# A change to a kernel

A Trainium2 kernel in Tile for eight cores. Each change is traced through the code before it is run; then its result is given, and at the end why.

## The inputs

From the reference program:

~~~python
D_MODEL = 1024
BATCH = 1
SEQ = 512
DEPTH = 1
CONV_WIDTH = 1024
CONV_K = 3
MLSTM_HEADS = 8
MLSTM_DQK = 128
MLSTM_DV = 128
MLSTM_CHUNK = 64
MLSTM_QK_W = MLSTM_HEADS * MLSTM_DQK
MLSTM_V_W = MLSTM_HEADS * MLSTM_DV
RMS_EPS = 1e-6
N_BRANCHES = 2
N_EXPERTS = 64
N_GROUPS = 8
TOPK_GROUPS = 4
GROUP_SCORE_TOPK = 2
TOP_K = 8
D_EXPERT = 256
D_SHARED = 256
ROUTED_SCALE = 2.5
PLE_DIM = 256
ALPHA = (2 * DEPTH) ** 0.25
BETA = (8 * DEPTH) ** -0.25
LN_EPS = 1e-5
IN_WIDTH = 3 * CONV_WIDTH + 2 * MLSTM_QK_W + 2 * MLSTM_V_W + 2 * MLSTM_HEADS + N_BRANCHES * D_MODEL
kernel_name = 'hybrid_conv_mlstm_moe_deepnorm'
_drawn_inputs = setup_float32
def setup_float32(seed: int = 0) -> dict:
    key = jax.random.key(0)
    ks = jax.random.split(key, 32)
    def nrm(k, shape, scale):
        return jax.random.normal(k, shape, jnp.float32) * scale
    H = MLSTM_HEADS
    return {
        'x': nrm(ks[0], (BATCH, SEQ, D_MODEL), 1.0),
        'p': nrm(ks[1], (DEPTH, BATCH, SEQ, PLE_DIM), 1.0),
        'w_in': nrm(ks[2], (DEPTH, D_MODEL, IN_WIDTH), D_MODEL ** -0.5),
        'conv_w': nrm(ks[3], (DEPTH, CONV_K, CONV_WIDTH), CONV_K ** -0.5),
        'b_igate': nrm(ks[4], (DEPTH, H), 0.1),
        'b_fgate': jnp.linspace(3.0, 6.0, H, dtype=jnp.float32)[None, :] + nrm(ks[5], (DEPTH, H), 0.1),
        'mlstm_norm_g': 1.0 + nrm(ks[6], (DEPTH, MLSTM_V_W), 0.02),
        'w_branch_a': nrm(ks[7], (DEPTH, CONV_WIDTH, D_MODEL), BETA * CONV_WIDTH ** -0.5),
        'w_branch_b': nrm(ks[8], (DEPTH, MLSTM_V_W, D_MODEL), BETA * MLSTM_V_W ** -0.5),
        'w_out': nrm(ks[9], (DEPTH, D_MODEL, D_MODEL), BETA * D_MODEL ** -0.5),
        'ln1_g': 1.0 + nrm(ks[10], (DEPTH, D_MODEL), 0.02),
        'ln1_b': nrm(ks[11], (DEPTH, D_MODEL), 0.02),
        'w_router': nrm(ks[12], (DEPTH, D_MODEL, N_EXPERTS), D_MODEL ** -0.5),
        'router_bias': nrm(ks[13], (DEPTH, N_EXPERTS), 0.01),
        'w_exp_gate': nrm(ks[14], (DEPTH, N_EXPERTS, D_MODEL, D_EXPERT), D_MODEL ** -0.5),
        'w_exp_up': nrm(ks[15], (DEPTH, N_EXPERTS, D_MODEL, D_EXPERT), D_MODEL ** -0.5),
        'w_exp_down': nrm(ks[16], (DEPTH, N_EXPERTS, D_EXPERT, D_MODEL), BETA * D_EXPERT ** -0.5),
        'w_sh_gate': nrm(ks[17], (DEPTH, D_MODEL, D_SHARED), D_MODEL ** -0.5),
        'w_sh_up': nrm(ks[18], (DEPTH, D_MODEL, D_SHARED), D_MODEL ** -0.5),
        'w_sh_down': nrm(ks[19], (DEPTH, D_SHARED, D_MODEL), BETA * D_SHARED ** -0.5),
        'w_ple_gate': nrm(ks[20], (DEPTH, D_MODEL, D_MODEL), D_MODEL ** -0.5),
        'w_ple_proj': nrm(ks[21], (DEPTH, PLE_DIM, D_MODEL), BETA * PLE_DIM ** -0.5),
        'ln2_g': 1.0 + nrm(ks[22], (DEPTH, D_MODEL), 0.02),
        'ln2_b': nrm(ks[23], (DEPTH, D_MODEL), 0.02),
    }
def setup_float32(seed=0):
    import zlib
    import numpy as np
    out = dict(_drawn_inputs(seed))
    spreads = {}
    factors = {'b_igate': 64.0, 'mlstm_norm_g': 4.488, 'ln2_g': 7.997, 'ln2_b': 8.225}
    for name, (base, spread) in spreads.items():
        noise = np.random.default_rng([zlib.crc32(name.encode()), seed]).standard_normal(out[name].shape)
        drawn = base * np.exp(spread * noise) if base else spread * noise
        out[name] = __import__('jax').numpy.asarray(drawn.astype(out[name].dtype))
    for name, factor in factors.items():
        out[name] = (out[name] * factor).astype(out[name].dtype)
    return out
def setup_inputs():
    return {k: jnp.asarray(v).astype(jnp.bfloat16) for k, v in setup_float32(0).items()}
~~~

## The kernel

This version passes the check below. Parts that the changes do not touch are left out, as marked.

~~~python
from concourse import mybir
import concourse.bass as bass
from concourse.libnrt import CoreAddress, get_dma_mask_from_physical, logical_to_physical_core_id
ACT = mybir.ActivationFunctionType
ALU = mybir.AluOpType
BF = mybir.dt.bfloat16
F32 = mybir.dt.float32
ALPHA = 2.0 ** 0.25
N_CORES = 8
CAP = 32
LIMIT = CAP
WINDOW = 4000
WOUT_TOP, BEFORE_MX, BEFORE_X1, AFTER_X1 = 7, 2, 7, 3
def input_shard_spec():
    sh = ("core_a", "core_b", "hbm")
    return {
        "conv_w": (None, None, sh),
        "b_igate": (None, sh),
        "b_fgate": (None, sh),
        "mlstm_norm_g": (None, sh),
        "w_branch_a": (None, None, sh),
        "w_branch_b": (None, None, sh),
# ... lines 23 to 31 left out
def kernel(tc, ins, outs):
    nc = tc.nc
    out = outs[0]
    G = [list(range(N_CORES))]
    pid = nc.sync.partition_id()
    vpid = nc.vector.partition_id()
    def sync_dep(later, earlier, why):
        tc.add_manual_dep(
            later.ins,
            earlier.ins.name,
            mybir.DependencyInfo(mybir.DependencyClass.Sync, mybir.DependencyReason.DATA),
            reason=why,
        )
    with tc.sbuf_pool(name="sb", bufs=1) as sb, tc.psum_pool(name="ps", bufs=8) as psp, tc.manual_schedule():
        def ps(shape, dt=F32, name="ps"):
            return psp.tile(shape, dt, name=name, tag="ps")
        pools = {"cur": sb}
        def P(shape, dt, name, tag=None):
            return sb.tile(shape, dt, name=name, tag=tag or name)
        mixctx = tc.sbuf_pool(name="mix", bufs=1)
        pools["cur"] = mixctx.__enter__()
        def T(shape, dt, name, tag=None, bufs=None):
            kw = {"bufs": bufs} if bufs else {}
            return pools["cur"].tile(shape, dt, name=name, tag=tag or name, **kw)
# ... lines 56 to 62 left out
        Q, K, O, CI, CO, CV, M0, M1, V = range(9)
        col = {CI: 0, CO: 1024, CV: 2048, Q: 3072, K: 4096, V: 5120, O: 6144, M0: 7184, M1: 8208}
        def load_win(b):
            nc.sync.dma_start(
                out=wvg[:, :, 0:128] if b == V else win[:, b],
                in_=ins["w_in"][0, :, bass.ds(pid * 128 + col[b], 128)].rearrange("(k p) c -> p k c", p=128),
            )
# ... lines 70 to 90 left out
        lnp = {}
        def load_ln(nm):
            lnp[nm] = P([128, 512], BF, nm)
            for f in range(2):
                load(lnp[nm][64 * f:64 * f + 64, :], ins[nm][0, 512 * f:512 * f + 512].partition_broadcast(64))
        chain = []
        behind, pending = [], []
        window = [WINDOW]
        def load(out, in_, ns=120):
            d = nc.sync.dma_start(out=out, in_=in_)
            if pending:
                sync_dep(d, pending.pop(), "leave the queue to the exchange")
            total = ns
            for before, ns_before in reversed(chain):
                if total + ns_before > window[0]:
                    sync_dep(d, before, "keep few loads in flight")
                    break
                total += ns_before
            chain.append((d, ns))
# ... lines 110 to 113 left out
        wout = P([128, 8, 1024], BF, "wout", tag="big16")
        def load_wout(qs):
            for q in qs:
                load(wout[:, q], ins["w_out"][0, 128 * q:128 * q + 128], 790)
# ... lines 118 to 132 left out
        wpg = P([128, 8, 128], BF, "wpg")
        wsgu = P([128, 2, 8, 32], BF, "wsgu")
# ... lines 135 to 139 left out
        for e in range(8):
            for dst, src in ((wg, "w_exp_gate"), (wu, "w_exp_up"), (wd, "w_exp_down")):
                for h in range(2):
                    if dst is wd:
                        todo.append((wd[:, e, h], ins[src][0, e, 128 * h:128 * h + 128]))
                    else:
                        todo.append((dst[:, e, 4 * h:4 * h + 4], ins[src][0, e].rearrange("(p k) c -> p k c", k=8)[:, 4 * h:4 * h + 4]))
        def load_experts(n):
            for _ in range(min(n, len(todo))):
                d, src = todo.pop(0)
                load(d, src, 790)
        marks = P([1, 8], F32, "marks")
        def mark(after=None):
            behind.append(after or nc.gpsimd.memset(marks[:, len(behind) % 8:len(behind) % 8 + 1], 0.0))
            pending.append(behind[-1])
        ident = P([128, 128], BF, "ident")
        identf = P([128, 128], F32, "identf")
# ... lines 157 to 165 left out
        warm_in = P([128, 512], BF, "warm_in")
# ... lines 167 to 186 left out
        nc.vector.scalar_tensor_tensor(out=alphaI[:, 1, :], in0=identf[:], scalar=ALPHA, in1=alphaI[:, 0, :], op0=ALU.mult, op1=ALU.subtract)
        def warm(n, cols=512):
            p = ps([128, 512], name="warm")
            for _ in range(n):
                nc.tensor.matmul(out=p[:, 0:cols], lhsT=ident[:], rhs=warm_in[:, 0:cols], start=True, stop=True)
        warm(5)
        def bcast(dst, src, stream=0, **kw):
            with tc.collective(replica_groups=G, shared_outs=[dst], sems=1, stream=stream) as cc:
                inc = cc.remote_dma_broadcast_einops(dst, src, remote_sem=cc.sems[0], **kw)
                cc.wait_inc(cc.sems[0], inc, acquire=[dst])
        xT = T([128, 8, 512], BF, "xT", tag="b8b")
        bgf = T([128, 2], F32, "bgf")
# ... lines 199 to 236 left out
        po = ps([128, 4, 128])
        def zo(i):
            for k in range(8):
                nc.tensor.matmul(out=po[:, i, :], lhsT=xT[:, k, 128 * i:128 * i + 128], rhs=win[:, O, k, :], start=(k == 0), stop=(k == 7))
# ... lines 241 to 257 left out
        nc.scalar.copy(ogt[:], po[:])
        def zT(b):
            p = ps([128, 512])
            for k in range(8):
                nc.tensor.matmul(out=p[:], lhsT=win[:, b, k, :], rhs=xT[:, k, :], start=(k == 0), stop=(k == 7))
            return p
# ... lines 264 to 267 left out
        D = []
# ... lines 269 to 287 left out
        pco = ps([128, 512])
        def part(p, b, ks):
            for k in ks:
                nc.tensor.matmul(out=p[:], lhsT=win[:, b, k, :], rhs=xT[:, k, :], start=(k == 0), stop=(k == 7))
        part(pco, CO, range(0, 4))
        W = []
        for i in range(4):
            pS = ps([128, 512 - 128 * i])
            nc.tensor.matmul(out=pS[:], lhsT=kT[:, 128 * i:128 * i + 128], rhs=qT[:, 128 * i:512], start=True, stop=True)
            Wi = T([128, 512 - 128 * i], BF, f"W{i}")
            nc.vector.tensor_tensor(out=Wi[:], in0=pS[:], in1=D[i][:], op=ALU.mult)
            W.append(Wi)
        pMt = ps([128, 4])
        for i in range(4):
            nc.tensor.matmul(out=pMt[:, i:i + 1], lhsT=Mr[:, 128 * i:128 * i + 128], rhs=onesf[0:1, 0:1], start=True, stop=True)
        enm = T([128, 4], F32, "enm")
        nc.vector.tensor_tensor(out=enm[:], in0=pMt[:], in1=Fc[:], op=ALU.add)
        nc.scalar.activation(enm[:], enm[:], ACT.Exp, scale=-1.0)
        part(pco, CO, range(4, 8))
        nc.gpsimd.tensor_scalar(out=ogt[:], in0=ogt[:], scalar1=1.0, scalar2=None, op0=ALU.add)
        nc.gpsimd.tensor_tensor(out=ogt[:], in0=ogt[:], in1=ng2[:].unsqueeze(1).to_broadcast([128, 4, 128]), op=ALU.mult)
        pnd = [ps([128, 2, 129]), ps([128, 2, 129])]
# ... lines 310 to 316 left out
        gt1 = T([128, 512], BF, "gt1")
        inc = ccb.remote_dma_broadcast_einops(yaA[:], yaT[:], remote_sem=ccb.sems[0], repeat="R (p k) f -> S (R p) k f", sizes={"k": 8})
        ccb.wait_inc(ccb.sems[0], inc, acquire=[yaA[:]])
        mark()
        load_wout(range(WOUT_TOP, 8))
# ... lines 322 to 329 left out
        for j in range(4):
            nc.scalar.activation(junk[:], pnd[j // 2][:, j % 2, 0:128], ACT.Square, scale=128.0 ** -0.5, accum_out=ssq[:, j:j + 1])
        nc.vector.tensor_tensor(out=den[:], in0=den[:], in1=enm[:], op=ALU.max)
        nc.vector.scalar_tensor_tensor(out=t2[:], in0=den[:], scalar=1e-6, in1=den[:], op0=ALU.mult, op1=ALU.mult)
        nc.vector.tensor_tensor(out=t2[:], in0=t2[:], in1=ssq[:], op=ALU.add)
        sc = T([128, 4], F32, "sc")
        nc.gpsimd.tensor_tensor(out=sc[:], in0=t2[:], in1=half_m[:].to_broadcast([128, 4]), op=ALU.pow)
        nc.scalar.activation(gt1[:], pm1[:], ACT.Tanh, scale=0.5)
        pm0 = ps([128, 512])
        part(pm0, M0, range(0, 5))
        yb = T([128, 4, 128], BF, "yb")
        pyT = ps([128, 4, 128], BF)
        for h in range(2):
            nc.vector.tensor_tensor(out=ogt[:, 2 * h:2 * h + 2, :], in0=pnd[h][:, :, 0:128], in1=ogt[:, 2 * h:2 * h + 2, :], op=ALU.mult)
        for j in range(4):
            nc.vector.tensor_scalar(out=yb[:, j, :], in0=ogt[:, j, :], scalar1=sc[:, j:j + 1], scalar2=None, op0=ALU.mult)
            nc.tensor.transpose(out=pyT[:, j, :], in_=yb[:, j, :], identity=ident[:])
        nc.vector.tensor_copy(ybT[:].rearrange("p (j c) -> p j c", j=4), pyT[:])
        part(pm0, M0, range(5, 8))
        nc.scalar.activation(gt0[:], pm0[:], ACT.Tanh, scale=0.5)
        nc.scalar.preload_act_table_set("silu_and_others")
        pA = ps([128, 512])
        for k in range(8):
            nc.tensor.matmul(out=pA[:], lhsT=wa[:, k, :], rhs=yaA[:, k, :], start=(k == 0), stop=(k == 7))
        inc = ccb.remote_dma_broadcast_einops(ybA, ybT[:], remote_sem=ccb.sems[1], repeat="R (p k) f -> S (R p) k f", sizes={"k": 8})
        ccb.wait_inc(ccb.sems[1], inc, acquire=[ybA])
        cxb.__exit__(None, None, None)
        mxA = T([128, 8, 64], BF, "mxA")
        x1A = P([128, 8, 1024], BF, "x1big", tag="big16b")[:, 0:4, :]
        gA = P([128, 4, 8], BF, "gA")
        cx = tc.collective(replica_groups=G, shared_outs=[mxA[:], x1A, gA[:]], sems=3, stream=1)
        cc = cx.__enter__()
        mark()
        load(wpg[:], ins["w_ple_gate"][0].rearrange("(p k) c -> p k c", k=8), 760)
        load(wsgu[:, 0], ins["w_sh_gate"][0].rearrange("(p k) c -> p k c", k=8), 180)
        load(wsgu[:, 1], ins["w_sh_up"][0].rearrange("(p k) c -> p k c", k=8), 180)
        load_experts(BEFORE_MX)
        for g in (gt0, gt1):
            nc.gpsimd.tensor_scalar(out=g[:], in0=g[:], scalar1=0.5, scalar2=0.5, op0=ALU.mult, op1=ALU.add)
        rbf = P([64, 64], F32, "rbf")
        nc.gpsimd.tensor_copy(rbf[:], rbb[:])
        mxa = T([128, 512], F32, "mxa", tag="f0")
        nc.vector.tensor_tensor(out=mxa[:], in0=gt0[:], in1=pA[:], op=ALU.mult)
        pgb = ps([128, 2, 4, 128], BF)
        for n, nm in enumerate(("ln1_g", "ln1_b")):
            for c in range(4):
                nc.tensor.transpose(out=pgb[:, n, c, :], in_=lnp[nm][:].rearrange("q (p c) -> q c p", c=4)[:, c, :], identity=ident[:])
        gbT = T([128, 2, 4, 2, 64], BF, "gbT", tag="gbT")
        nc.scalar.copy(gbT[:].rearrange("p n c f q -> p (n c f q)"), pgb[:].rearrange("p n c q -> p (n c q)"))
        wrg = P([128, 8, 64], F32, "wrg")
        for f in range(2):
            nc.vector.tensor_tensor(
                out=wrg[:, 4 * f:4 * f + 4, :], in0=wrb[:, 4 * f:4 * f + 4, :],
                in1=gbT[:, 0, :, f, :], op=ALU.mult)
        ph = [ps([128, 256]), ps([128, 256])]
        for h in range(2):
            for f in range(2):
                for n in range(2):
                    nc.tensor.matmul(out=ph[h][64 * f:64 * f + 64, :], lhsT=alphaI[:, n, 64 * f:64 * f + 64], rhs=xres[:, 256 * h:256 * h + 256], start=(n == 0), stop=False)
        mxb = T([128, 512], F32, "mxb", tag="f1")
        mx = T([128, 512], BF, "mx", tag="kT")
# ... lines 391 to 394 left out
        for h in range(2):
            hs = slice(256 * h, 256 * h + 256)
            nc.vector.tensor_tensor(out=mxb[:, hs], in0=gt1[:, hs], in1=pB[h][:], op=ALU.mult)
            last = nc.vector.tensor_tensor(out=mx[:, hs], in0=mxa[:, hs], in1=mxb[:, hs], op=ALU.add)
        inc = cc.remote_dma_broadcast_einops(mxA[:], mx[:], remote_sem=cc.sems[0], rearrange="R q (S a) -> S q R a")
        cc.wait_inc(cc.sems[0], inc, acquire=[mxA[:]])
        mark(last)
        load_experts(BEFORE_X1)
        pT = P([128, 2, 4, 128], BF, "pT")
        ppt = ps([128, 2, 4, 128], BF)
        for kk in range(2):
            for t in range(4):
                nc.tensor.transpose(out=ppt[:, kk, t, :], in_=psb[:, t, 128 * kk:128 * kk + 128], identity=ident[:])
        nc.scalar.copy(pT[:], ppt[:])
        psum_gb = ps([64, 2, 64])
        for n in range(2):
            for f in range(2):
                for c in range(4):
                    nc.tensor.matmul(out=psum_gb[:, n, :], lhsT=gbT[:, n, c, f, :], rhs=wrb[:, 4 * f + c, :], start=(f == 0 and c == 0), stop=(f == 1 and c == 3))
        gbw = P([64, 2, 64], F32, "gbw")
        nc.vector.tensor_scalar(out=gbw[:, 0, :], in0=psum_gb[:, 0, :], scalar1=-1.0, scalar2=None, op0=ALU.mult)
        nc.vector.tensor_copy(gbw[:, 1, :], psum_gb[:, 1, :])
        for h in range(2):
            for k in range(8):
                for f in range(2):
                    lo = 512 * f + 256 * h
                    nc.tensor.matmul(out=ph[h][64 * f:64 * f + 64, :], lhsT=mxA[:, k, :], rhs=wout[:, k, lo:lo + 256], start=False, stop=(k == 7))
        mixctx.__exit__(None, None, None)
        moectx = tc.sbuf_pool(name="moe", bufs=1, reuse_waits="tile")
        pools["cur"] = moectx.__enter__()
        def norm_stats(pin, tagp):
            pmm = ps([128, 2], name="pmm")
            nc.tensor.matmul(out=pmm[:], lhsT=onesf[0:1, :], rhs=eps[:], start=True, stop=False)
            st = T([128, len(pin), 6], F32, tagp + "st")
            for n in range(len(pin)):
                nc.vector.bn_stats(out=st[:, n, :], in_=pin[n])
            mv = T([128, 2], F32, tagp + "mv")
            nc.vector.bn_aggr(out=mv[:], in_=st[:])
            nc.vector.scalar_tensor_tensor(out=mv[:, 1:2], in0=mv[:, 0:1], scalar=mv[:, 0:1], in1=mv[:, 1:2], op0=ALU.mult, op1=ALU.add)
            nc.tensor.matmul(out=pmm[:], lhsT=pair[:], rhs=mv[:], start=False, stop=True)
            mm = T([128, 2], F32, tagp + "mm")
            nc.vector.tensor_copy(mm[:], pmm[:])
            va_ = T([128, 1], F32, tagp + "va")
            nc.vector.scalar_tensor_tensor(out=va_[:], in0=mm[:, 0:1], scalar=mm[:, 0:1], in1=mm[:, 1:2], op0=ALU.mult, op1=ALU.subtract, reverse1=True)
            rs = T([128, 1], F32, tagp + "rs")
            nc.gpsimd.tensor_tensor(out=rs[:], in0=va_[:], in1=half_m[:], op=ALU.pow)
            return mm, rs
        def norm_half(h, c, out, pin, pieces, mm, rs, g, b):
            for n, (c0, w) in enumerate(pieces):
                if c0 // 256 == h:
                    hs = slice(c0, c0 + w)
                    nc.vector.scalar_tensor_tensor(out=c[:, hs], in0=pin[n], scalar=mm[:, 0:1], in1=g[:, hs], op0=ALU.subtract, op1=ALU.mult)
            hs = slice(256 * h, 256 * h + 256)
            nc.vector.scalar_tensor_tensor(out=out[:, hs], in0=c[:, hs], scalar=rs[:], in1=b[:, hs], op0=ALU.mult, op1=ALU.add)
        r1 = T([128, 512], F32, "r1")
        pxt = ps([128, 4, 128])
        xrT = T([128, 4, 128], F32, "xrT")
        pin1 = [ph[0][:], ph[1][:]]
        mm1, rs1 = norm_stats(pin1, "n1")
        ppj = ps([128, 4, 128])
        for t in range(4):
            for kk in range(2):
                nc.tensor.matmul(out=ppj[:, t, :], lhsT=pT[:, kk, t, :], rhs=wpp[:, kk, :], start=(kk == 0), stop=(kk == 1))
        for h in range(2):
            nc.scalar.copy(r1[:, 256 * h:256 * h + 256], ph[h][:])
        for c in range(4):
            nc.tensor.transpose(out=pxt[:, c, :], in_=r1[:].rearrange("q (p c) -> q c p", c=4)[:, c, :], identity=identf[:])
        nc.scalar.copy(xrT[:], pxt[:])
        ppr = P([128, 4, 128], F32, "ppr")
        nc.scalar.mul(ppr[:], ppj[:], 0.5)
        warm(3)
        plg = ps([64, 64])
        for c in range(4):
            for f in range(2):
                nc.tensor.matmul(out=plg[:], lhsT=xrT[:, c, 64 * f:64 * f + 64], rhs=wrg[:, 4 * f + c, :], start=(c == 0 and f == 0), stop=(c == 3 and f == 1))
        c1 = T([128, 512], F32, "n1c")
        x1 = T([128, 512], F32, "x1")
        x1b = T([128, 512], BF, "x1b")
        inc = 0
        for h in range(2):
            hs = slice(256 * h, 256 * h + 256)
            norm_half(h, c1, x1b, pin1, ((0, 256), (256, 256)), mm1, rs1, lnp["ln1_g"], lnp["ln1_b"])
            for f in range(2):
                lo = 512 * f + 256 * h
                inc += cc.remote_dma_broadcast_einops(
                    x1A[:, :, lo:lo + 256], x1b[64 * f:64 * f + 64, hs], remote_sem=cc.sems[1],
                    repeat="R (p t) f -> S (R p) t f", sizes={"t": 4})
        cc.wait_inc(cc.sems[1], inc, acquire=[x1A])
        mark()
        load_experts(AFTER_X1)
        lg = T([64, 64], F32, "lg")
        nc.vector.scalar_tensor_tensor(out=lg[:], in0=gbw[:, 0, :], scalar=mm1[0:64, 0:1], in1=plg[:], op0=ALU.mult, op1=ALU.add)
        nc.vector.scalar_tensor_tensor(out=lg[:], in0=lg[:], scalar=rs1[0:64, :], in1=gbw[:, 1, :], op0=ALU.mult, op1=ALU.add)
        sco = T([64, 64], F32, "sco")
        nc.scalar.activation(sco[:], lg[:], ACT.Tanh, scale=0.5)
        nc.vector.tensor_scalar(out=sco[:], in0=sco[:], scalar1=0.5, scalar2=0.5, op0=ALU.mult, op1=ALU.add)
        sel = T([64, 64], F32, "sel")
        nc.vector.tensor_tensor(out=sel[:], in0=sco[:], in1=rbf[:], op=ALU.add)
        srt = T([64, 8, 8], F32, "srt")
        for g in range(8):
            nc.vector.max(out=srt[:, g, :], in_=sel[:, 8 * g:8 * g + 8])
        gsc = T([64, 8], F32, "gsc")
        nc.vector.tensor_tensor(out=gsc[:], in0=srt[:, :, 0], in1=srt[:, :, 1], op=ALU.add)
        gso = T([64, 8], F32, "gso")
        nc.vector.max(out=gso[:], in_=gsc[:])
        gpen = T([64, 8], F32, "gpen")
        nc.vector.tensor_scalar(out=gpen[:], in0=gsc[:], scalar1=gso[:, 3:4], scalar2=-1.0e30, op0=ALU.is_lt, op1=ALU.mult)
        selm = T([64, 8, 8], F32, "selm")
        nc.vector.tensor_tensor(out=selm[:], in0=sel[:].rearrange("p (g e) -> p g e", g=8), in1=gpen[:].unsqueeze(2).to_broadcast([64, 8, 8]), op=ALU.add)
        top = T([64, 8], F32, "top")
        nc.vector.max(out=top[:], in_=selm[:].rearrange("p g e -> p (g e)"))
        wsel = T([64, 64], F32, "wsel")
        nc.vector.scalar_tensor_tensor(out=wsel[:], in0=selm[:].rearrange("p g e -> p (g e)"), scalar=top[:, 7:8], in1=sco[:], op0=ALU.is_ge, op1=ALU.mult)
        wsum = T([64, 1], F32, "wsum")
        last = nc.vector.reduce_sum(out=wsum[:], in_=wsel[:], axis=mybir.AxisListType.X)
        wrec = T([64, 1], F32, "wrec")
        nc.vector.reciprocal(wrec[:], wsum[:])
        gat = T([64, 64], BF, "gat")
        nc.vector.tensor_scalar(out=gat[:], in0=wsel[:], scalar1=wrec[:], scalar2=2.5, op0=ALU.mult, op1=ALU.mult)
        inc = cc.remote_dma_broadcast_einops(gA[:], gat[:], remote_sem=cc.sems[2], rearrange="R (p t) (S e) -> S (R p) t e", sizes={"t": 4})
        cc.wait_inc(cc.sems[2], inc, acquire=[gA[:]])
        mark(last)
        load_experts(6)
        load(wsd[0:32, :], ins["w_sh_down"][0])
        load_experts(2)
        load_ln("ln2_g")
        load_experts(2)
        load_ln("ln2_b")
        load_experts(48)
        cx.__exit__(None, None, None)
        warm(9)
        x1T = T([128, 8, 4, 128], BF, "x1T", tag="c8")
        for t in range(4):
            pt = ps([128, 8, 128], BF)
            for k in range(8):
                nc.tensor.transpose(out=pt[:, k, :], in_=x1A[:, t, :].rearrange("p (d k) -> p k d", k=8)[:, k, :], identity=ident[:])
            nc.vector.tensor_copy(x1T[:, 0:5, t, :], pt[:, 0:5])
            nc.scalar.copy(x1T[:, 5:8, t, :], pt[:, 5:8])
        ppg = ps([128, 4, 128])
        def ple_gate(ts):
            for t in ts:
                for k in range(8):
                    nc.tensor.matmul(out=ppg[:, t, :], lhsT=x1T[:, k, t, :], rhs=wpg[:, k, :], start=(k == 0), stop=(k == 7))
        ple_gate((0, 1))
        msk = T([128, 4, 8], BF, "msk")
        nc.vector.tensor_scalar(out=msk[:], in0=gA[:], scalar1=0.0, scalar2=None, op0=ALU.is_gt)
        ppos = ps([128, 64])
        nc.tensor.matmul(out=ppos[:, 0:32], lhsT=tris[:], rhs=msk[:].rearrange("p t e -> p (t e)"), start=True, stop=True)
        nc.tensor.matmul(out=ppos[0:1, 32:64], lhsT=ones_b[:], rhs=msk[:].rearrange("p t e -> p (t e)"), start=True, stop=True)
        ple_gate((2, 3))
        GT = T([128, 9, 128], BF, "GT")
        pos = T([128, 32], F32, "pos")
        nc.vector.scalar_tensor_tensor(out=pos[:], in0=ppos[:, 0:32], scalar=1.0, in1=msk[:].rearrange("p t e -> p (t e)"), op0=ALU.add, op1=ALU.mult)
        count = T([1, 32], F32, "count")
        nc.scalar.copy(count[:], ppos[0:1, 32:64])
        S = T([128, 32, CAP], BF, "S")
        SW = T([128, 32, CAP], BF, "SW")
        for t in range(4):
            sl = slice(8 * t, 8 * t + 8)
            nc.vector.tensor_tensor(
                out=S[:, sl, :], in0=iota[:].unsqueeze(1).to_broadcast([128, 8, CAP]),
                in1=pos[:, sl].unsqueeze(2).to_broadcast([128, 8, CAP]), op=ALU.is_equal)
            nc.gpsimd.tensor_tensor(
                out=SW[:, sl, :], in0=S[:, sl, :],
                in1=gA[:, t, :].unsqueeze(2).to_broadcast([128, 8, CAP]), op=ALU.mult)
        xe = P([128, 8, 4, 256], BF, "xe", tag="big16")
        n_ev = 0
        for tp in range(2):
            for k in range(8):
                pg = ps([128, 2, 256])
                for tt in range(2):
                    t = 2 * tp + tt
                    nc.tensor.matmul(out=pg[:, tt, :], lhsT=x1A[:, t, :].rearrange("p (d k) -> p k d", k=8)[:, k, :], rhs=S[:, 8 * t:8 * t + 8, :].rearrange("p e c -> p (e c)"), start=True, stop=True)
                eng = nc.vector.tensor_copy if n_ev % 2 == 1 and n_ev != 15 else nc.scalar.copy
                n_ev += 1
                eng(xe[:, k, 2 * tp:2 * tp + 2, :], pg[:])
        plt = T([128, 4, 128], F32, "plt")
        nc.scalar.activation(plt[:], ppg[:], ACT.Tanh, scale=0.5)
        psh = ps([128, 2, 128])
        for gu in range(2):
            for k in range(8):
                for t in range(4):
                    nc.tensor.matmul(out=psh[32 * t:32 * t + 32, gu, :], lhsT=wsgu[:, gu, k, :], rhs=x1T[:, k, t, :], start=(k == 0), stop=(k == 7))
        shs = T([128, 128], F32, "shs")
        nc.scalar.activation(shs[:], psh[:, 0, :], ACT.Silu)
        nc.vector.tensor_tensor(out=GT[:, 8, :], in0=shs[:], in1=psh[:, 1, :], op=ALU.mult)
        nc.vector.scalar_tensor_tensor(out=x1[:], in0=c1[:], scalar=rs1[:], in1=lnp["ln1_b"][:], op0=ALU.mult, op1=ALU.add)
        ple = T([128, 4, 128], BF, "ple")
        nc.vector.scalar_tensor_tensor(out=ple[:], in0=plt[:], scalar=1.0, in1=ppr[:], op0=ALU.add, op1=ALU.mult)
        pleA = T([64, 8, 128], BF, "pleA")
        bcast(pleA[:], ple[:], rearrange="R (S p) t c -> S (p t) R c", sizes={"t": 4})
        oe = P([128, 8, 1024], BF, "oe", tag="big16b")
        r2 = T([128, 512], F32, "r2")
        def gate_up(e):
            pgu = ps([128, 2, 2, 4, CAP])
            for gu, w in ((0, wg), (1, wu)):
                for f in range(2):
                    for k in range(8):
                        nc.tensor.matmul(out=pgu[:, gu, f], lhsT=w[:, e, k, 128 * f:128 * f + 128], rhs=xe[:, k, :, CAP * e:CAP * e + CAP], start=(k == 0), stop=(k == 7))
            sg = T([128, 2, 128], BF, "sg", bufs=2)
            nc.scalar.activation(sg[:], pgu[:, 0].rearrange("p f t c -> p f (t c)"), ACT.Silu)
            hT = T([128, 2, 128], BF, "hT", bufs=2)
            nc.vector.tensor_tensor(out=hT[:], in0=sg[:], in1=pgu[:, 1].rearrange("p f t c -> p f (t c)"), op=ALU.mult)
            return hT
        def down(e, hT):
            for hf in range(2):
                pd = ps([128, 512])
                for f in range(2):
                    nc.tensor.matmul(out=pd[:], lhsT=hT[:, f, :], rhs=wd[:, e, f, 512 * hf:512 * hf + 512], start=(f == 0), stop=(f == 1))
                eng = nc.vector.tensor_copy if hf == 0 else nc.scalar.copy
                eng(oe[:, e, 512 * hf:512 * hf + 512], pd[:])
        def crowded():
            yy = P([128, 4, 1024], F32, "yy", tag="big16")
            gres = T([128, 4, 8], F32, "gres")
            g2 = T([128, 4, 8], F32, "g2")
            diag = [T([128, 2, 4, 128], BF, f"diag{n}", tag=tag) for n, tag in enumerate(("xrT", "plt"))]
            sgx = T([128, 512], BF, "sgx", tag="x1b")
            hx = T([128, 4, 2, 128], BF, "hx", tag="r1")
            banks = [ps([128, 512], name="crowd") for _ in range(4)]
            with tc.If(n_over > 0):
                nc.vector.scalar_tensor_tensor(out=gres[:], in0=pos[:].rearrange("p (t e) -> p t e", t=4), scalar=LIMIT + 0.5, in1=gA[:], op0=ALU.is_gt, op1=ALU.mult)
                for t in range(4):
                    for j in range(4):
                        nc.sync.dma_start(out=g2[32 * t:32 * t + 32, j, :], in_=gres[32 * j:32 * j + 32, t, :])
                for n in range(2):
                    nc.vector.memset(diag[n][:], 0.0)
                    for t in range(4):
                        ts = slice(32 * t, 32 * t + 32)
                        nc.vector.tensor_copy(diag[n][ts, :, :, ts], GT[ts, 0:4, 64 * n:64 * n + 64].rearrange("p e (j c) -> p j e c", j=2))
                for j in range(4):
                    for hf in range(2):
                        pc = banks[(2 * j + hf) % 4]
                        for e in range(4):
                            nc.tensor.matmul(out=pc[:], lhsT=diag[j // 2][:, j % 2, e, :], rhs=oe[:, e, 512 * hf:512 * hf + 512], start=(e == 0), stop=(e == 3))
                        eng = nc.vector.tensor_copy if hf == 0 else nc.scalar.copy
                        eng(yy[:, j, 512 * hf:512 * hf + 512], pc[:])
                with tc.For_i(0, n_over) as i:
                    e = nc.values_load(which[:, bass.ds(i, 1)], min_val=0, max_val=7)
                    for f in range(2):
                        pgx, pux = banks[2 * f:2 * f + 2]
                        for w, pp in ((wg, pgx), (wu, pux)):
                            for k in range(8):
                                nc.tensor.matmul(out=pp[:], lhsT=w[:, bass.ds(e, 1), k, 128 * f:128 * f + 128].squeeze(1), rhs=x1T[:, k].rearrange("p t c -> p (t c)"), start=(k == 0), stop=(k == 7))
                        nc.scalar.activation(sgx[:], pgx[:], ACT.Silu)
                        nc.vector.tensor_tensor(out=hx[:, :, f].rearrange("p j (t c) -> p t j c", t=4), in0=sgx[:].rearrange("p (t j c) -> p t j c", t=4, j=4), in1=pux[:].rearrange("p (t j c) -> p t j c", t=4, j=4), op=ALU.mult)
                    for j in range(4):
                        for hf in range(2):
                            pd = banks[(2 * j + hf) % 4]
                            for f in range(2):
                                nc.tensor.matmul(out=pd[:], lhsT=hx[:, j, f], rhs=wd[:, bass.ds(e, 1), f, 512 * hf:512 * hf + 512].squeeze(1), start=(f == 0), stop=(f == 1))
                            ys = yy[:, j, 512 * hf:512 * hf + 512]
                            nc.vector.scalar_tensor_tensor(out=ys, in0=pd[:], scalar=g2[:, j, bass.ds(e, 1)], in1=ys, op0=ALU.mult, op1=ALU.add)
                nc.vector.tensor_copy(oe[:, 0:4, :], yy[:])
                nc.vector.memset(GT[:, 0:4, :], 0.0)
                for t in range(4):
                    ts = slice(32 * t, 32 * t + 32)
                    for j in range(4):
                        nc.vector.tensor_copy(GT[ts, j, 32 * j:32 * j + 32], ident[ts, ts])
        for t in range(1, 4):
            nc.gpsimd.tensor_copy(wsd[32 * t:32 * t + 32, :], wsd[0:32, :])
        prev = gate_up(0)
        for e in range(1, 8):
            cur = gate_up(e)
            if e == 7:
                crowded()
            down(e - 1, prev)
            prev = cur
            if e == 1:
                pGT = ps([128, 8, 128], BF)
                for ee in range(8):
                    for t in range(4):
                        nc.tensor.transpose(out=pGT[32 * t:32 * t + 32, ee, :], in_=SW[:, 8 * t + ee, :], identity=ident[:], tile_position=(0, 32 * t))
                nc.vector.tensor_copy(GT[:, 0:8, :], pGT[:])
            if e == 2:
                ppl = ps([128, 512])
                for f in range(2):
                    nc.tensor.matmul(out=ppl[64 * f:64 * f + 64, :], lhsT=ident[0:64, 0:64], rhs=pleA[:, 4 * f:4 * f + 4, :].rearrange("p r c -> p (r c)"), start=True, stop=True, tile_position=(0, 64 * f))
                nc.vector.scalar_tensor_tensor(out=r2[:], in0=x1[:], scalar=ALPHA, in1=ppl[:], op0=ALU.mult, op1=ALU.add)
            if e == 3:
                full = T([1, 8], F32, "full")
                nc.vector.tensor_reduce(out=full[:], in_=count[:].rearrange("p (t e) -> p e t", t=4), axis=mybir.AxisListType.X, op=ALU.max)
                over = T([1, 9], F32, "over")
                nc.vector.tensor_scalar(out=over[:, 0:8], in0=full[:], scalar1=LIMIT + 0.5, scalar2=None, op0=ALU.is_gt)
                nc.vector.reduce_sum(out=over[:, 8:9], in_=over[:, 0:8], axis=mybir.AxisListType.X)
                nc.vector.scalar_tensor_tensor(out=full[:], in0=full[:], scalar=8.0, in1=iota8[:], op0=ALU.mult, op1=ALU.add)
                nc.vector.max(out=over[:, 0:8], in_=full[:])
                which = T([1, 16], mybir.dt.int32, "which")
                nc.vector.tensor_copy(which[:, 0:9], over[:])
                nc.vector.tensor_scalar(out=which[:, 0:8], in0=which[:, 0:8], scalar1=7, scalar2=None, op0=ALU.bitwise_and)
            if e == 5:
                n_over = nc.values_load(which[:, 8:9], min_val=0, max_val=8)
        down(7, prev)
        yr = T([128, 8, 512], BF, "yr", tag="d8")
        fin = T([128, 8, 512], BF, "fin", tag="c8")
        pieces = ((0, 128), (128, 128), (256, 128), (384, 128))
        cx = tc.collective(replica_groups=G, shared_outs=[yr[:], fin[:]], sems=6)
        cc = cx.__enter__()
        for n, (c0, w) in enumerate(pieces):
            py = [ps([128, 2, w], name=f"py{n}{t}") for t in range(4)]
            def cols(a):
                return a.rearrange("p (h f) -> p h f", h=2)[:, :, c0:c0 + w]
            for e in range(9):
                for t in range(4):
                    ts = slice(32 * t, 32 * t + 32)
                    nc.tensor.matmul(out=py[t][:], lhsT=GT[ts, (e + 8) % 9, :], rhs=cols(wsd[ts, :] if e == 0 else oe[ts, e - 1, :]), start=(e == 0), stop=(e == 8), tile_position=(32 * t, 0))
            yp = T([128, 4, 2, w], BF, f"yp{n}")
            for t in range(4):
                eng = nc.vector.tensor_copy if t % 2 == 0 else nc.scalar.copy
                eng(yp[:, t], py[t][:])
            inc = 0
            for hf in range(2):
                inc += cc.remote_dma_broadcast_einops(yr[64 * hf:64 * hf + 64, :, c0:c0 + w], yp[:, :, hf, :], remote_sem=cc.sems[n], rearrange="R (S p) t f -> S (p t) R f", sizes={"t": 4})
            cc.wait_inc(cc.sems[n], inc, acquire=[yr[:, :, c0:c0 + w]])
        pr = []
        for n, (c0, w) in enumerate(pieces):
            pr.append(ps([128, w], name="pr"))
            for hf in range(2):
                hs = slice(64 * hf, 64 * hf + 64)
                nc.tensor.matmul(out=pr[n][hs, :], lhsT=identf[hs, hs], rhs=r2[hs, c0:c0 + w], start=True, stop=False, tile_position=(64 * hf, 64 * hf))
        for n, (c0, w) in enumerate(pieces):
            for R in range(8):
                for hf in range(2):
                    hs = slice(64 * hf, 64 * hf + 64)
                    nc.tensor.matmul(out=pr[n][hs, :], lhsT=ident[hs, hs], rhs=yr[hs, R, c0:c0 + w], start=False, stop=(R == 7), tile_position=(64 * hf, 64 * hf))
        pin2 = [p[:] for p in pr]
        mm2, rs2 = norm_stats(pin2, "n2")
        c2 = T([128, 512], F32, "n2c")
        o2 = T([128, 512], BF, "o2")
        for h in range(2):
            norm_half(h, c2, o2, pin2, pieces, mm2, rs2, lnp["ln2_g"], lnp["ln2_b"])
        for arm in tc.SwitchCoreId([mybir.EngineType.Pool]):
            rank = arm.logical % 8
# ... lines 727 to 733 left out
            if rank == 0:
                total = sum(get_dma_mask_from_physical(c, chip[0]).bit_count() for c in chip)
                for h in range(2):
                    cc.wait_inc(cc.sems[4 + h], total, acquire=[fin[:, :, 256 * h:256 * h + 256]])
        cx.__exit__(None, None, None)
        for h in range(2):
# ... lines 740 to 747 left out
~~~

## The check

Each version is built for the chip and then run in the instruction-level simulator with its race detector on. The run must end, and the outputs must be finite and agree with the reference within bounds. A version can fail by a data race, a semaphore race, a deadlock, NaN or inf, wrong values, a read of memory that it has not written, or a refusal by the build. The simulator fills memory that was never written with NaN and refuses most reads of bytes that still belong to an earlier tile. Tile gives a tile its slot at its first write; tiles of one tag take their slots in the order in which the code first writes them, while other ready work may be reordered; a deadlock over slots is found when the kernel is built. The race detector takes semaphore waits and drains, with what follows from them, as order. Queue order serves between TensorE's matmuls and transposes, except in the row-tile case below; on another engine it does not order a compute instruction's write after an earlier compute instruction's read, whatever the distance. It also counts as data races, when nothing orders them, two engines on one PSUM bank and 32-partition quadrant, reads included; two matmuls from different row tiles of one tiling mode into one bank and quadrant; and two Pool instructions in which different Q7 cores both read or both write the same 16 partitions, the cores being counted from each operand's start partition. A wait on an engine's compute instruction covers its earlier compute instructions. Most reads of SBUF or PSUM bytes last written under another tensor's name are refused, padding included.

## Change 1, to the kernel above

~~~diff
--- before.py
+++ after.py
@@ -357,7 +357,7 @@
         mxA = T([128, 8, 64], BF, "mxA")
         x1A = P([128, 8, 1024], BF, "x1big", tag="big16b")[:, 0:4, :]
         gA = P([128, 4, 8], BF, "gA")
-        cx = tc.collective(replica_groups=G, shared_outs=[mxA[:], x1A, gA[:]], sems=3, stream=1)
+        cx = tc.collective(replica_groups=G, shared_outs=[mxA[:], x1A, gA[:]], sems=4, stream=1)
         cc = cx.__enter__()
         mark()
         load(wpg[:], ins["w_ple_gate"][0].rearrange("(p k) c -> p k c", k=8), 760)
@@ -451,18 +451,17 @@
         xrT = T([128, 4, 128], F32, "xrT")
         pin1 = [ph[0][:], ph[1][:]]
         mm1, rs1 = norm_stats(pin1, "n1")
+        for h in range(2):
+            nc.scalar.copy(r1[:, 256 * h:256 * h + 256], ph[h][:])
+        for c in range(4):
+            nc.tensor.transpose(out=pxt[:, c, :], in_=r1[:].rearrange("q (p c) -> q c p", c=4)[:, c, :], identity=identf[:])
         ppj = ps([128, 4, 128])
         for t in range(4):
             for kk in range(2):
                 nc.tensor.matmul(out=ppj[:, t, :], lhsT=pT[:, kk, t, :], rhs=wpp[:, kk, :], start=(kk == 0), stop=(kk == 1))
-        for h in range(2):
-            nc.scalar.copy(r1[:, 256 * h:256 * h + 256], ph[h][:])
-        for c in range(4):
-            nc.tensor.transpose(out=pxt[:, c, :], in_=r1[:].rearrange("q (p c) -> q c p", c=4)[:, c, :], identity=identf[:])
         nc.scalar.copy(xrT[:], pxt[:])
         ppr = P([128, 4, 128], F32, "ppr")
         nc.scalar.mul(ppr[:], ppj[:], 0.5)
-        warm(3)
         plg = ps([64, 64])
         for c in range(4):
             for f in range(2):
@@ -470,16 +469,23 @@
         c1 = T([128, 512], F32, "n1c")
         x1 = T([128, 512], F32, "x1")
         x1b = T([128, 512], BF, "x1b")
-        inc = 0
+        def by_k(a, h):
+            return a.rearrange("q (p k) -> q p k", k=8)[:, :, 4 * h:4 * h + 4]
         for h in range(2):
             hs = slice(256 * h, 256 * h + 256)
-            norm_half(h, c1, x1b, pin1, ((0, 256), (256, 256)), mm1, rs1, lnp["ln1_g"], lnp["ln1_b"])
+            nc.vector.scalar_tensor_tensor(out=c1[:, hs], in0=ph[h][:], scalar=mm1[:, 0:1], in1=lnp["ln1_g"][:, hs], op0=ALU.subtract, op1=ALU.mult)
+        for h in range(2):
+            hs = slice(256 * h, 256 * h + 256)
+            nc.vector.scalar_tensor_tensor(
+                out=x1b[:, hs].rearrange("q (p k) -> q p k", k=4), in0=by_k(c1[:], h), scalar=rs1[:],
+                in1=by_k(lnp["ln1_b"][:], h), op0=ALU.mult, op1=ALU.add)
+            inc = 0
             for f in range(2):
-                lo = 512 * f + 256 * h
+                lo = 512 * h + 256 * f
                 inc += cc.remote_dma_broadcast_einops(
-                    x1A[:, :, lo:lo + 256], x1b[64 * f:64 * f + 64, hs], remote_sem=cc.sems[1],
+                    x1A[:, :, lo:lo + 256], x1b[64 * f:64 * f + 64, hs], remote_sem=cc.sems[(1, 3)[h]],
                     repeat="R (p t) f -> S (R p) t f", sizes={"t": 4})
-        cc.wait_inc(cc.sems[1], inc, acquire=[x1A])
+            cc.wait_inc(cc.sems[(1, 3)[h]], inc, acquire=[x1A[:, :, 512 * h:512 * h + 512]])
         mark()
         load_experts(AFTER_X1)
         lg = T([64, 64], F32, "lg")
@@ -522,26 +528,43 @@
         load_ln("ln2_b")
         load_experts(48)
         cx.__exit__(None, None, None)
-        warm(9)
+        warm(2)
+        ppg = ps([128, 4, 128])
+        psh = ps([128, 2, 128])
+        for p in (ppg, psh):
+            nc.tensor.matmul(out=p[:], lhsT=ident[:], rhs=warm_in[:, 0:p.shape[1] * 128].rearrange("p (a c) -> p a c", c=128), start=True, stop=False)
+        def x1k(t, k):
+            return x1A[:, t, :].rearrange("p (h d k) -> p h k d", h=2, k=4)[:, k // 4, k % 4]
         x1T = T([128, 8, 4, 128], BF, "x1T", tag="c8")
-        for t in range(4):
-            pt = ps([128, 8, 128], BF)
-            for k in range(8):
-                nc.tensor.transpose(out=pt[:, k, :], in_=x1A[:, t, :].rearrange("p (d k) -> p k d", k=8)[:, k, :], identity=ident[:])
-            nc.vector.tensor_copy(x1T[:, 0:5, t, :], pt[:, 0:5])
-            nc.scalar.copy(x1T[:, 5:8, t, :], pt[:, 5:8])
-        ppg = ps([128, 4, 128])
-        def ple_gate(ts):
+        for h in range(2):
+            for tp in range(2):
+                pt = ps([128, 2, 4, 128], BF)
+                for tt in range(2):
+                    t = 2 * tp + tt
+                    for k in range(4):
+                        nc.tensor.transpose(out=pt[:, tt, k, :], in_=x1k(t, 4 * h + k), identity=ident[:])
+                    eng = nc.vector.tensor_copy if h == 1 and tp == 1 else nc.scalar.copy
+                    eng(x1T[:, 4 * h:4 * h + 4, t, :], pt[:, tt])
+            if h == 0:
+                warm(1)
+        def ple_gate(h, ts):
             for t in ts:
-                for k in range(8):
-                    nc.tensor.matmul(out=ppg[:, t, :], lhsT=x1T[:, k, t, :], rhs=wpg[:, k, :], start=(k == 0), stop=(k == 7))
-        ple_gate((0, 1))
+                for k in range(4 * h, 4 * h + 4):
+                    nc.tensor.matmul(out=ppg[:, t, :], lhsT=x1T[:, k, t, :], rhs=wpg[:, k, :], start=False, stop=(k == 7 and t == 3))
+        def shared(h):
+            for gu in range(2):
+                for k in range(4 * h, 4 * h + 4):
+                    for t in range(4):
+                        nc.tensor.matmul(out=psh[32 * t:32 * t + 32, gu, :], lhsT=wsgu[:, gu, k, :], rhs=x1T[:, k, t, :], start=False, stop=(k == 7 and gu == 1))
+        ple_gate(0, range(4))
+        ple_gate(1, (0, 1))
+        shared(0)
         msk = T([128, 4, 8], BF, "msk")
         nc.vector.tensor_scalar(out=msk[:], in0=gA[:], scalar1=0.0, scalar2=None, op0=ALU.is_gt)
         ppos = ps([128, 64])
         nc.tensor.matmul(out=ppos[:, 0:32], lhsT=tris[:], rhs=msk[:].rearrange("p t e -> p (t e)"), start=True, stop=True)
         nc.tensor.matmul(out=ppos[0:1, 32:64], lhsT=ones_b[:], rhs=msk[:].rearrange("p t e -> p (t e)"), start=True, stop=True)
-        ple_gate((2, 3))
+        ple_gate(1, (2, 3))
         GT = T([128, 9, 128], BF, "GT")
         pos = T([128, 32], F32, "pos")
         nc.vector.scalar_tensor_tensor(out=pos[:], in0=ppos[:, 0:32], scalar=1.0, in1=msk[:].rearrange("p t e -> p (t e)"), op0=ALU.add, op1=ALU.mult)
@@ -557,6 +580,8 @@
             nc.gpsimd.tensor_tensor(
                 out=SW[:, sl, :], in0=S[:, sl, :],
                 in1=gA[:, t, :].unsqueeze(2).to_broadcast([128, 8, CAP]), op=ALU.mult)
+        plt = T([128, 4, 128], F32, "plt")
+        nc.scalar.activation(plt[:], ppg[:], ACT.Tanh, scale=0.5)
         xe = P([128, 8, 4, 256], BF, "xe", tag="big16")
         n_ev = 0
         for tp in range(2):
@@ -564,17 +589,15 @@
                 pg = ps([128, 2, 256])
                 for tt in range(2):
                     t = 2 * tp + tt
-                    nc.tensor.matmul(out=pg[:, tt, :], lhsT=x1A[:, t, :].rearrange("p (d k) -> p k d", k=8)[:, k, :], rhs=S[:, 8 * t:8 * t + 8, :].rearrange("p e c -> p (e c)"), start=True, stop=True)
+                    nc.tensor.matmul(out=pg[:, tt, :], lhsT=x1k(t, k), rhs=S[:, 8 * t:8 * t + 8, :].rearrange("p e c -> p (e c)"), start=True, stop=True)
                 eng = nc.vector.tensor_copy if n_ev % 2 == 1 and n_ev != 15 else nc.scalar.copy
                 n_ev += 1
                 eng(xe[:, k, 2 * tp:2 * tp + 2, :], pg[:])
-        plt = T([128, 4, 128], F32, "plt")
-        nc.scalar.activation(plt[:], ppg[:], ACT.Tanh, scale=0.5)
-        psh = ps([128, 2, 128])
-        for gu in range(2):
-            for k in range(8):
-                for t in range(4):
-                    nc.tensor.matmul(out=psh[32 * t:32 * t + 32, gu, :], lhsT=wsgu[:, gu, k, :], rhs=x1T[:, k, t, :], start=(k == 0), stop=(k == 7))
+        shared(1)
+        pGT = ps([128, 8, 128], BF)
+        for ee in range(8):
+            for t in range(4):
+                nc.tensor.transpose(out=pGT[32 * t:32 * t + 32, ee, :], in_=SW[:, 8 * t + ee, :], identity=ident[:], tile_position=(0, 32 * t))
         shs = T([128, 128], F32, "shs")
         nc.scalar.activation(shs[:], psh[:, 0, :], ACT.Silu)
         nc.vector.tensor_tensor(out=GT[:, 8, :], in0=shs[:], in1=psh[:, 1, :], op=ALU.mult)
@@ -660,10 +683,6 @@
             down(e - 1, prev)
             prev = cur
             if e == 1:
-                pGT = ps([128, 8, 128], BF)
-                for ee in range(8):
-                    for t in range(4):
-                        nc.tensor.transpose(out=pGT[32 * t:32 * t + 32, ee, :], in_=SW[:, 8 * t + ee, :], identity=ident[:], tile_position=(0, 32 * t))
                 nc.vector.tensor_copy(GT[:, 0:8, :], pGT[:])
             if e == 2:
                 ppl = ps([128, 512])
~~~

### Trace

1. Hunks in order.
- `sems=3` becomes `sems=4` on the stream 1 collective.
- The `r1` copies and the `pxt` transposes move ahead of the `ppj` matmuls; `warm(3)` goes.
- `norm_half` for LN1 is written out. `x1b` gets a new column order, `lo` becomes `512 * h + 256 * f`, half 0 uses `cc.sems[1]`, half 1 `cc.sems[3]`, each with its own `wait_inc`.
- `warm(9)` becomes `warm(2)`. `ppg` and `psh` are opened early by `start=True` matmuls of `ident` and `warm_in`; later matmuls use `start=False`. `pt` becomes `[128, 2, 4, 128]`, `x1k` replaces the `(d k)` view, and `shared(h)` splits the shared expert.
- `plt` moves before the `xe` loop.
- The gather uses `x1k`; `shared(1)` and the `pGT` transposes follow it.
- At `e == 1` only the `GT` copy remains.

2. Semaphores. Uses are 0 for `mxA`, 1 and 3 for `x1A`, and 2 for `gA`, so index 3 exists with `sems=4`. `inc = 0` now stands inside the `h` loop: each half sums two broadcasts (f = 0, 1) on one semaphore and waits for that sum. Could half 1's increments satisfy half 0's wait? `remote_sem=cc.sems[(1, 3)[h]]` gives them different semaphores. Could waiting for half 0 before sending half 1 stop the cores from advancing? Every core sends both of its half 0 broadcasts before that wait, and they depend on no half 1 data, so there is no cycle.

3. Moved `r1` block. `r1[:, 0:256]` and `r1[:, 256:512]` are written from `ph[0]` and `ph[1]` by ScalarE; `pxt` transposes read all of `r1`. VectorE `bn_stats` reads the same `ph` banks, and VectorE's `c1` operation reads them again. Two engines reading one bank is a collision by the Trainium skill's PSUM page, but both accesses are of one tile, so the bank tracking of dependencies serializes them. `ppj` still gets written before `nc.scalar.mul(ppr[:], ppj[:], 0.5)`, and `pxt` before `nc.scalar.copy(xrT[:], pxt[:])`. PE waits on ScalarE, and ScalarE waits on `ph`, which was finished earlier; no cycle appears.

4. LN1 layout. Does the new column order still name the right feature?
- The source row is q = 64f + token, and column j holds feature 512f + j.
- `by_k(c1[:], h)` picks columns 8p + 4h + k', with p 0..63 and k' 0..3: shape `[128, 64, 4]`.
- The output `x1b[:, hs]` as `(p k)` with k=4 has the same shape, at column 256h + 4p + k'.
- The broadcast puts it at `x1A` column 512h + 256f + 4p + k'.
- `x1k(t, k)` reads 512(k//4) + 4d + k%4, d 0..127. With d = 64f + p this is the same column, and it holds feature 512f + 8p + 4h + k' = 8d + k.
Samples: k=0, d=0 reads column 0, feature 0. k=5, d=70 reads 512+280+1 = 793; there h=1, f=1, p=6, k'=1, giving feature 512+48+4+1 = 565 = 8·70+5. k=7, d=127 reads 1023, feature 1023. The previous view `"p (d k) -> p k d"` gave 8d + k as well, so `wpg`, `wsgu`, `wg` and `wu`, laid out `(p k)`, still match. The crowded branch reads `x1T[:, k]`, whose k meaning is unchanged.

5. LN1 order and arithmetic. A half of `x1b` now reads `c1` columns from both old halves (8p+4h+k' spans 0..511). The first loop writes both `c1` halves before the second begins. `x1b` half 1 is written while half 0 may be in transfer; columns 256..511 and 0..255 are disjoint. The operands are legal: one PSUM input for `c1`, SBUF inputs starting at partition 0 for `x1b`. The later `x1[:] = c1 * rs1 + ln1_b` uses the natural order of `c1`, which is untouched.

6. Arrival. The transposes with h=0 read k 0..3, columns 0..511, acquired on `sems[1]`; h=1 reads 512..1023, acquired on `sems[3]`. The two acquired ranges together cover all of `x1A`, so the gather is covered too.

7. Pre-opened accumulators. `ppg` is 4·128 fp32 = 2 KiB, one bank; `psh` is 1 KiB in its own bank. The `rhs` is `warm_in[:, 0:512]` as `[128,4,128]` and `warm_in[:, 0:256]` as `[128,2,128]`; the shapes agree. The `start=True` matmul writes 128 partitions and all columns, so every written-bit that later matmuls use is set. Then `ppg[:, t]` receives k 0..3 and k 4..7, all `start=False`, eight additions per t, with no second clear. In the old form, `start=(k == 0)` for t=1 cleared the whole bank's bits, harmless as t=0 was complete; interleaving halves that way would have lost sums, and the single opener avoids it. For `psh`, t selects quadrant 32t and gu selects columns; each receives k 0..7. `stop` is set only on the last matmuls; the skill's PSUM page says `last_mm` has no observable effect.

8. What does the opener leave? It leaves ident.T @ `warm_in` = `warm_in`, so correctness needs `warm_in` to be zero. The lines after its declaration are left out; `warm` discards its product, so printed code does not settle the value. Its bytes have been written, since `warm(5)` already reads all 512 columns in the passing kernel. The risk is wrong values if the fill is nonzero.

9. `pt`. `[128, 2, 4, 128]` bf16 is 2048 bytes, one bank. After tt=0's four transposes an evacuation reads `pt[:, 0]` while PE goes on to tt=1 in the same bank. Does that collide? Both accesses are to one tile, and the bank-level dependency makes PE wait for the copy. For h=1, tp=1, both copies are on VectorE; elsewhere both are on ScalarE. The writes are `x1T[:, 4h:4h+4, t]`: (h,t) covers 2×4 blocks, all of `x1T`, before `ple_gate(0, ...)` reads.

10. PSUM slots. Could `psh`, held across the gather, block the pool? At the gather the long-lived tile is `psh`; `ppg` is released by the earlier `plt`, and `ppos` by `pos` and `count`. A strict ring of eight would have stalled the old form: `ppg` was followed by `ppos` and sixteen `pg` before `plt` on ScalarE. Slots therefore come from free ones, and about seven serve `pg`. After that `psh` is freed by `shs` and the `GT[:, 8, :]` multiply, which need only `shared(1)`. `pGT` then holds one slot over `gate_up(0)`, `gate_up(1)` and `down(0)`, whose four tiles are freed by copies that precede the `GT` copy. `pGT` is gone long before the four `banks` at e=7.

11. Moved `pGT`. It reads `SW`, all four slices of which are issued on Pool above; PE waits for Pool, and Pool waits for `S` and `gA` only. Output quadrants 32t with K=128 have one row tile, so no row-tile conflict arises. `GT[:, 0:8, :]` and `GT[:, 8, :]` are disjoint and both precede the final combine.

12. `plt`. ScalarE now waits for `ple_gate(1, (2, 3))`, which PE issues before the gather; `ple` is computed later. No wait is lost with the removed warm-ups, since their tiles were never read by another engine.

13. Weighing. The index permutation closes exactly, the semaphores are separate, accumulation bits are opened once per bank, and slots suffice. The riskiest access is the `start=False` accumulation on `ppg` and `psh`; the covering `start=True` matmul closes the bits, while the zero content of `warm_in` stays unseen. The forecast is a pass, with wrong values as the leading alternative.

Verdict before the run: it passes the check (chance of passing: 82 in 100).

### Result

The version passed the check.

## Why change 1 passed

A near version was refused by the build:

~~~text
AssertionError: matmul: the stationary operand (lhsT) lowers to [[8192, 128], [512, 2], [1, 64]], which must be a [K, M] pattern with exactly one free dimension (got 3 dims including the partition dim); slice or rearrange lhsT so its free dims merge (the compiler back end: "RHS AP can only have one free dimension")
~~~

From that version to this one:

~~~diff
--- before.py
+++ after.py
@@ -470,6 +470,6 @@
         x1 = T([128, 512], F32, "x1")
         x1b = T([128, 512], BF, "x1b")
-        def by_k(a):
-            return a.rearrange("q (p k) -> q k p", k=8)
+        def by_k(a, h):
+            return a.rearrange("q (p k) -> q p k", k=8)[:, :, 4 * h:4 * h + 4]
         for h in range(2):
             hs = slice(256 * h, 256 * h + 256)
@@ -478,13 +478,13 @@
             hs = slice(256 * h, 256 * h + 256)
             nc.vector.scalar_tensor_tensor(
-                out=x1b[:, hs].rearrange("q (k p) -> q k p", k=4), in0=by_k(c1[:])[:, 4 * h:4 * h + 4, :], scalar=rs1[:],
-                in1=by_k(lnp["ln1_b"][:])[:, 4 * h:4 * h + 4, :], op0=ALU.mult, op1=ALU.add)
+                out=x1b[:, hs].rearrange("q (p k) -> q p k", k=4), in0=by_k(c1[:], h), scalar=rs1[:],
+                in1=by_k(lnp["ln1_b"][:], h), op0=ALU.mult, op1=ALU.add)
             inc = 0
             for f in range(2):
-                lo = 512 * f + 256 * h
+                lo = 512 * h + 256 * f
                 inc += cc.remote_dma_broadcast_einops(
                     x1A[:, :, lo:lo + 256], x1b[64 * f:64 * f + 64, hs], remote_sem=cc.sems[(1, 3)[h]],
                     repeat="R (p t) f -> S (R p) t f", sizes={"t": 4})
-            cc.wait_inc(cc.sems[(1, 3)[h]], inc, acquire=[x1A[:, :, 512 * f + 256 * h:512 * f + 256 * h + 256] for f in range(2)])
+            cc.wait_inc(cc.sems[(1, 3)[h]], inc, acquire=[x1A[:, :, 512 * h:512 * h + 512]])
         mark()
         load_experts(AFTER_X1)
@@ -529,7 +529,11 @@
         load_experts(48)
         cx.__exit__(None, None, None)
-        warm(4)
+        warm(2)
+        ppg = ps([128, 4, 128])
+        psh = ps([128, 2, 128])
+        for p in (ppg, psh):
+            nc.tensor.matmul(out=p[:], lhsT=ident[:], rhs=warm_in[:, 0:p.shape[1] * 128].rearrange("p (a c) -> p a c", c=128), start=True, stop=False)
         def x1k(t, k):
-            return x1A[:, t, :].rearrange("p (f k d) -> p k f d", f=2, k=8)[:, k]
+            return x1A[:, t, :].rearrange("p (h d k) -> p h k d", h=2, k=4)[:, k // 4, k % 4]
         x1T = T([128, 8, 4, 128], BF, "x1T", tag="c8")
         for h in range(2):
@@ -544,15 +548,13 @@
             if h == 0:
                 warm(1)
-        ppg = ps([128, 4, 128])
-        psh = ps([128, 2, 128])
         def ple_gate(h, ts):
             for t in ts:
                 for k in range(4 * h, 4 * h + 4):
-                    nc.tensor.matmul(out=ppg[:, t, :], lhsT=x1T[:, k, t, :], rhs=wpg[:, k, :], start=(k == 0), stop=(k == 7))
+                    nc.tensor.matmul(out=ppg[:, t, :], lhsT=x1T[:, k, t, :], rhs=wpg[:, k, :], start=False, stop=(k == 7 and t == 3))
         def shared(h):
             for gu in range(2):
                 for k in range(4 * h, 4 * h + 4):
                     for t in range(4):
-                        nc.tensor.matmul(out=psh[32 * t:32 * t + 32, gu, :], lhsT=wsgu[:, gu, k, :], rhs=x1T[:, k, t, :], start=(k == 0), stop=(k == 7))
+                        nc.tensor.matmul(out=psh[32 * t:32 * t + 32, gu, :], lhsT=wsgu[:, gu, k, :], rhs=x1T[:, k, t, :], start=False, stop=(k == 7 and gu == 1))
         ple_gate(0, range(4))
         ple_gate(1, (0, 1))
~~~

The gather passes `x1k(t, k)` as `lhsT`, and the build requires the stationary operand to have exactly one free dimension; this rule comes from the message. The near version stored the 1024 columns as `(f k d)`, so `x1k` left `[512, 2], [1, 64]`, two runs of 64 that cannot merge, and it was refused. Here `lo = 512 * h + 256 * f` puts both f blocks of one h next to each other, and `x1b[:, hs].rearrange("q (p k) -> q p k", k=4)` keeps k innermost. `"p (h d k) -> p h k d"` indexed by `k // 4, k % 4` then leaves one free dimension, step 4, count 128. Column 512h + 256f + 4p + k' holds feature 512f + 8p + 4h + k', so the values agree with the `(p k)` weights.

The near version had a second hazard, not run: `start=(k == 0)` with `ple_gate(0, range(4))`. By the Trainium skill's PSUM page a `first_mm` clears the whole bank's bits in the quadrants it writes, so the start of t=1 clears those of t=0, and the k=4 matmul of t=0 would overwrite its sum. Here one `start=True` matmul opens each of `ppg` and `psh`, and the rest use `start=False`. That needs `warm_in` to be zero; its fill is not printed.

On a chip. No chip run of this version is shown, and a pass in the simulator leaves that open.

The trace in hindsight. Step 4 decided the values and step 7 the accumulation, but no step asked whether `x1k(t, k)` keeps one free dimension, the near version's fault. Step 2 supposes "waiting for half 0 before sending half 1"; `wait_inc` executes nothing by default and holds later users of the acquired range, which half 1's sends do not touch, so neither of them waits. Step 10 says of `gate_up(0)`, `gate_up(1)` and `down(0)` that "four tiles are freed by copies"; only the two `pd` tiles are, while the two `pgu` tiles are freed by the Silu activation and the multiply. Step 8 rested on the left-out fill of `warm_in`; the pass makes a zero fill likely. Step 10's free-slot reading was inferred from the old form; the build found no slot deadlock.

To carry over. When a broadcast buffer's column order changes, derive the step and count of each view used as a matmul's `lhsT` and check that one free dimension remains. When accumulation groups in one PSUM bank and quadrant are split and interleaved, check that only one matmul clears the bits there.
